# A change to a kernel

A Trainium2 kernel in raw Bass. Each change is traced through the code before it is run; then its result is given, and at the end why.

## The inputs

From the reference program:

~~~python
D_MODEL = 1024
BATCH = 1
SEQ = 512
DEPTH = 1
N_HEADS_A = 8
HEAD_DIM_A = 64
ROT_DIM = HEAD_DIM_A // 4
ROPE_THETA = 500000.0
N_HEADS_IDX = 8
HEAD_DIM_IDX = 64
TOPK_MAX = 256
Q_BLOCK = 128
N_HEADS_R = 4
HEAD_DIM_RK = 128
HEAD_DIM_RV = 256
RET_CHUNK = 128
RET_THETA = 10000.0
D_FF = 2816
NORM_EPS = 1e-6
NEG = -1e30
SPLIT_SIZES = (
    N_HEADS_A * HEAD_DIM_A,
    N_HEADS_A * HEAD_DIM_A,
    N_HEADS_A * HEAD_DIM_A,
    N_HEADS_IDX * HEAD_DIM_IDX,
    HEAD_DIM_IDX,
    N_HEADS_IDX,
    N_HEADS_R * HEAD_DIM_RK,
    N_HEADS_R * HEAD_DIM_RK,
    N_HEADS_R * HEAD_DIM_RV,
    N_HEADS_R * HEAD_DIM_RV,
    D_MODEL,
    D_MODEL,
)
D_IN = sum(SPLIT_SIZES)
D_MIX = D_MODEL
NSA_HEADS = 8
NSA_KV_GROUPS = 2
NSA_HEAD_DIM = 64
NSA_HPG = NSA_HEADS // NSA_KV_GROUPS
CMP_BLOCK = 32
CMP_STRIDE = 16
CMP_HIDDEN = 256
SLC_BLOCK = 64
SLC_TOPK = 8
WINDOW = 512
FORCE_SCORE = 1e4
GLA_HEADS = 4
GLA_DK = 64
GLA_DV = 128
GLA_GATE_RANK = 16
GLA_TAU = 16.0
def setup_inputs(seed=0):
    out = dict(first_inputs(seed))
    for name, value in second_inputs(seed + 1).items():
        if name != "x":
            out[name + "_2"] = value
    return out
def setup_inputs(seed=0):
    import zlib
    import numpy as np
    out = dict(_drawn_inputs(seed))
    spreads = {}
    factors = {'b_ada': 4.107,
     'norm1_w': 7.286,
     'gn_w': 8.0,
     'norm2_w': 7.428,
     'nsa_q_norm_2': 8.0,
     'nsa_k_norm_2': 8.0,
     'cmp_pos_k_2': 8.0,
     'cmp_pos_v_2': 2.724,
     'gla_b_gate_2': 2.895,
     'conv_b_2': 4.06,
     'gla_out_norm_2': 2.957}
    for name, (base, spread) in spreads.items():
        noise = np.random.default_rng([zlib.crc32(name.encode()), seed]).standard_normal(out[name].shape)
        drawn = base * np.exp(spread * noise) if base else spread * noise
        out[name] = __import__('jax').numpy.asarray(drawn.astype(out[name].dtype))
    for name, factor in factors.items():
        out[name] = (out[name] * factor).astype(out[name].dtype)
    return out
~~~

## The kernel

This version passes the check below. Parts that the changes do not touch are left out, as marked.

~~~python
import numpy as np
import concourse.bass as bass
from concourse import mybir
from contextlib import ExitStack
S, D, P, T = 512, 1024, 128, 4
FF = 2816
NEG = -1e30
GONE = -3e38
def const_columns():
    f = np.float32
    p = np.arange(P)
    tri = np.where(p[None, :] <= p[:, None], 0.0, NEG)
# ... lines 13 to 19 left out
    after = (same & (p[:, None] > p[None, :])).astype(f)
# ... lines 21 to 33 left out
    cols = {
# ... lines 35 to 40 left out
    return {k: np.ascontiguousarray(v.reshape(P, -1), dtype=f) for k, v in cols.items()}
def offsets(widths):
    at, out = 0, {}
    for k, n in widths:
        out[k] = (at, n)
        at += n
    return out, at
PRM = [("n1", 8), ("n2", 8), ("an", 8), ("fn", 8), ("c", 8), ("cw", 132), ("cb", 44), ("gq", 64), ("gk", 192),
# ... lines 49 to 58 stand in the diff
    def w_in(names, among=None):
        at = {"ik": 2048, "iq": 1536, "qa": 0, "ka": 512, "va": 1024, "qr": 2120, "kr": 2632, "vr0": 3144, "vr1": 3656,
              "gr0": 4168, "gr1": 4680, "ga0": 5192, "ga1": 5704, "gb0": 6216, "gb1": 6728}
# ... lines 62 to 79 stand in the diff
    block("2kv", "w_in_2", 8, [(512, 512)])
    block("2gqk", "w_in_2", 8, [(1304, 512)])
    block("2nq", "w_in_2", 8, [(0, 512)])
    block("2go", "w_in_2", 8, [(2344, 512)])
    block("2ck", "cmp_w1_k_2", 16, [(0, 256)], 4)
    block("2cv", "cmp_w1_v_2", 16, [(0, 256)], 4)
    for n in (0, 1):
        block(f"2wg{n}", "w_out_2", 4, [(512 * n, 512)], first=4)
    for n in (0, 1):
        block(f"2wn{n}", "w_out_2", 4, [(512 * n, 512)])
    for j in range(11):
        block(f"2up{j}", ("w_up_2", "w_up_2"), 8, [(256 * j, 256), (FF + 256 * j, 256)])
    block("2dn", "w_down_2", 22, [(0, 1024)], 1)
    return plan
class Queue:
    def __init__(self, sem):
        self.sem, self.n, self.ops, self.seen = sem, 0, [], {}
    def wait(self, *producers):
        for p in producers:
# ... lines 99 to 104 left out
            if self.seen.get(sem.name, 0) < v:
                self.seen[sem.name] = v
                self.ops.append((lambda e, sem=sem, v=v: e.wait_ge(sem, v), None, 0))
    def __call__(self, make, *producers, sig=True):
# ... lines 109 to 111 left out
        self.ops.append((make, self.sem if sig else None, 1))
# ... lines 113 to 115 left out
    def dma(self, out, in_, sem, count, *producers):
        self.wait(*producers)
        self.ops.append((lambda e: e.dma_start(out, in_), sem, 16))
        return (sem, count)
# ... lines 120 to 124 left out
class Ring:
    def __init__(self, slots):
        self.slots, self.n, self.free = slots, 0, [None] * len(slots)
    def take(self):
        k = self.n % len(self.slots)
        self.n += 1
        free = self.free[k]
        assert free != "held"
        self.free[k] = "held"
        return k, self.slots[k], free
def program(nc, x_in, cst_in, prm_in, bc_in, brow_in, wst, out):
    f32, f32r = mybir.dt.float32, mybir.dt.float32r
    ALU, ACT, AX = mybir.AluOpType, mybir.ActivationFunctionType, mybir.AxisListType
    MUL, ADD, SUB, MAX = ALU.mult, ALU.add, ALU.subtract, ALU.max
# ... lines 139 to 145 left out
    with ctx:
# ... lines 147 to 158 left out
        PRMT = sb("PRMT", [P, NPRM])
        BC = sb("BC", [P, D])
        G = sb("G", [P, D])
        with nc.sbuf_tensor("EH", [P, 2, S], f32r) as EH, nc.sbuf_tensor("EL", [P, 2, S], f32r) as EL:
            pass
        ACC = sb("ACC", [P, 2, D])
        MC = sb("MC", [P, 32])
# ... lines 166 to 171 left out
        bank = [ctx.enter_context(nc.psum_tensor(f"bank{i}", [P, 512], f32)) for i in range(8)]
        bfree = [None] * 8
        pe, act, dve, sp = (Queue(sem(n)) for n in ("s_pe", "s_act", "s_dve", "s_sp"))
        s_raw = [sem(f"s_raw{i}") for i in range(NR)]
        s_row = [sem(f"s_row{i}") for i in range(2)]
# ... lines 177 to 182 left out
        def W(name, a=0, n=None):
            o, w = PO[name]
            return PRMT[:, o + a:o + (w if n is None else a + n)]
        def A(o, n):
            return AR[:, o:o + n]
        def tt(o, a, b, op, *w):
            return dve(lambda e: e.tensor_tensor(o, a, b, op), *w)
        def ts(o, a, s1, s2, op0, op1, *w):
            if s2 is None:
                return dve(lambda e: e.tensor_scalar(o, a, s1, None, op0), *w)
            return dve(lambda e: e.tensor_scalar(o, a, s1, s2, op0, op1), *w)
        def stt(o, a, s, b, op0, op1, *w):
            return dve(lambda e: e.scalar_tensor_tensor(out=o, in0=a, scalar=s, in1=b, op0=op0, op1=op1), *w)
# ... lines 196 to 199 left out
        def fn(o, a, f, *w, **kw):
            return act(lambda e: e.activation(o, a, f, **kw), *w)
        def acopy(o, a, *w):
            return fn(o, a, ACT.Copy, *w)
        def recip(o, a, *w):
            return dve(lambda e: e.reciprocal(o, a), *w)
# ... lines 206 to 217 left out
        def ring(slots, free=None):
# ... lines 219 to 221 left out
        clock, later, side, pending = [0], [], [], []
# ... lines 223 to 225 left out
        def defer(ticks, f):
            later.append((clock[0] + ticks, f))
# ... lines 228 to 234 left out
        def tick():
# ... lines 236 to 238 left out
            for entry in list(side):
                if clock[0] % entry[1] == 0 and next(entry[0], "end") == "end":
                    side.remove(entry)
        def settle():
            run_due(1 << 30)
        def finish():
            settle()
            for entry in list(side):
                for _ in entry[0]:
                    settle()
                side.remove(entry)
            settle()
        prm = sp.dma(PRMT[:, :], prm_in, s_prm, 16)
        xl = sp.dma(X[:, :, :], x_in.rearrange("(t p) d -> p t d", p=P), s_xin, 16)
        EARLY = CO["dmask"][0]
        cst0 = sp.dma(CST[:, 0:EARLY], cst_in[:, 0:EARLY], s_cst, 16)
        offs, o = [], 0
        for c in chunks:
            offs.append(o)
            o += P * c[4] * sum(n for _, n in c[5])
        offs.append(o)
        state = {"dma": NP, "next": NP}
# ... lines 261 to 264 left out
        def release(v, tok):
            avail.append((v, tok))
# ... lines 267 to 272 left out
        got, acc_ready, acc_seen, acc_free = {}, {}, {}, [None, None]
        def load():
            while state["dma"] < min(len(chunks), state["next"] + NR) and raw_free[state["dma"] % NR] != "held":
                i = state["dma"]
                s, n = i % NR, (offs[i + 1] - offs[i]) // P
                src = wst[offs[i]:offs[i + 1]].rearrange("(p n) -> p n", p=P)
                sp.dma(raw[:, s, 0:n], src, s_raw[s], 16 * ((i - NP) // NR + 1), raw_free[s])
                state["dma"] += 1
        def advance(upto):
            while state["next"] < min(upto, state["dma"]):
                i = state["next"]
                key, k = chunks[i][0:2]
                n = (offs[i + 1] - offs[i]) // P
                s = i % NR
                here = (s_raw[s], 16 * ((i - NP) // NR + 1))
# ... lines 288 to 296 stand in the diff
                elif key in ("2ck", "2cv"):
                    got[i] = (s, n, here)
                    raw_free[s] = "held"
                else:
                    found = slot_for(i)
                    if found is None:
                        return
                    v, free = found
                    a = fn(HI[v][:, 0:n], raw[:, s, 0:n], ACT.Copy, here, free)
                    def rest(i=i, s=s, v=v, n=n, here=here, a=a, free=free):
                        b = tt(LO[v][:, 0:n], raw[:, s, 0:n], HI[v][:, 0:n].bitcast(f32), SUB, here, a, free)
                        raw_free[s] = [a, b]
                        got[i] = (v, n, b)
                        load()
                    pending.append(rest)
                    raw_free[s] = "held"
                state["next"] += 1
                load()
        def ahead(i, n):
            seen = 0
            while i + 1 < len(chunks) and seen < n:
                i += 1
                seen += not chunks[i][0].startswith("ada")
            advance(i + 1)
        def part(key, j):
            i = place[key, j]
# ... lines 323 to 327 left out
            kt = chunks[i][4]
            return HI[v][:, 0:n].rearrange("p (k c) -> p k c", k=kt), LO[v][:, 0:n].rearrange("p (k c) -> p k c", k=kt), t, v
        def whole(key, j):
            ahead(place[key, j], NH - 1)
            s, n, t = got[place[key, j]]
            return raw[:, s, 0:n].rearrange("p (k c) -> p k c", k=chunks[place[key, j]][4]), t, s
        def weights(key, j):
            ahead(place[key, j], NH + 1)
            return part(key, j)
        SC = ST[:, 0:8]
# ... lines 338 to 346 stand in the diff
        def first_sums():
            for i in range(NP):
                g, k = int(chunks[i][0][3:]), chunks[i][1]
                for q in (0, 1):
                    acc_ready[g] = stt(ACC[:, g, :], LAND[i % 4][:, 1024 * q:1024 * q + 1024], SC[:, k + q:k + q + 1], ACC[:, g, :], MUL, ADD,
                                       (s_pre[i % 4], 16 * (i // 4 + 1)), acc_ready[g], silu_c)
                acc_seen[g] = k + 2
                if i == NP - 3:
                    landed = acc_ready[g]
                if i < 4:
                    sp.dma(LAND[i], wst[offs[i + 4]:offs[i + 5]].rearrange("(p n) -> p n", p=P), s_pre[i], 32, acc_ready[g])
            sp.wait(landed)
            load()
        def feature_sum(g, to, b):
            assert acc_seen[g] == 8
            a = ACC[:, g % 2, :]
            for j in range(8):
# ... lines 364 to 369 stand in the diff
            assert acc_seen[g] == 8
            for n in (0, 1):
                t = mm(bank[b[n]][:, :], C("ones"), ACC[:, g % 2, 512 * n:512 * n + 512], True, True,
# ... lines 373 to 378 stand in the diff
            return fn(ss, ss, ACT.Sqrt, a, scale=1.0 / n, bias=C("eps")[0:src.shape[0], :])
        def norm_root(t, rings, ready):
            k, xn, fr = rings[0].take()
            return k, xn, rms(X[:, t, :], D, ST[:, 16 + t:17 + t], xn, ready, fr, cst0)
        def norm_rows(t, root):
            k, xn, r = root
            ss = ST[:, 16 + t:17 + t]
            return k, xn, ts(xn, X[:, t, :], ss, None, MUL, None, recip(ss, ss, r))
        def norm_turn(t, rings, rows, gain, shift, gready, hfree, banks):
            k, xn, ready = rows
            kf, full, fr = rings[1].take()
            x, e, his, los = {}, {}, {}, {}
            for n in (0, 1):
                for j in range(4):
                    q = 4 * n + j
                    x[n] = tr(bank[banks[n]][:, j * P:(j + 1) * P], xn[:, q * P:(q + 1) * P], ready, bfree[banks[n]], cst0, sig=(j == 3))
            rings[0].free[k] = x[1]
            b0, b1 = (bank[b] for b in banks)
            for j in range(4):
                e[0] = fn(full[:, j * P:(j + 1) * P], b0[:, j * P:(j + 1) * P], ACT.Identity, x[0], fr, gready,
                          scale=gain[:, j:j + 1], bias=0.0 if shift is None else shift[:, j:j + 1])
# ... lines 400 to 403 left out
            if shift is not None:
                e[1] = tt(dst[1], dst[1], shift[:, 4:8].unsqueeze(2).broadcast_to([P, 4, P]), ADD, e[1])
# ... lines 406 to 408 left out
            def rest():
                for n in (0, 1):
                    los[n] = tt(Hl[:, 4 * n:4 * n + 4, t * P:(t + 1) * P], dst[n], hi[n].bitcast(f32), SUB, his[n], hfree)
                rings[1].free[kf] = [his[1], los[1]]
                return los[1]
            return rest
        NORM1 = (ring([A(6144 + 1024 * i, 1024) for i in range(4)]), ring([A(10240, 1024), G[:, :]]))
        rows = [norm_rows(t, norm_root(t, NORM1, xl)) for t in range(T)]
        first_sums()
        sh1 = feature_sum(0, MC[:, 0:8], 6)
        s1 = feature_sum(1, MC[:, 8:16], 7)
        m1 = stt(MC[:, 8:16], MC[:, 8:16], 1.0, W("n1"), ADD, MUL, s1, prm)
        cst = sp.dma(CST[:, EARLY:NCST], cst_in[:, EARLY:NCST], s_cst2, 16)
        gn = sp.dma(BC[:, :], bc_in[0], s_bc, 16, m1)
        ready_h = {}
        def norm1(t):
            if t < T:
                ready_h[t] = norm_turn(t, NORM1, rows[t], MC[:, 8:16], MC[:, 0:8], [m1, sh1], None, (4 + 2 * (t % 2), 5 + 2 * (t % 2)))()
        advance(place["iq", 1])
# ... lines 428 to 430 left out
        def tokens(key, nk, width, lhs, ready, evac):
            per = chunks[place[key, 0]][4]
            for j in range(nk // per):
                h, l, w, v = weights(key, j)
                for t in range(T):
                    for q in range(per):
                        k = per * j + q
                        end = k == nk - 1
                        tok = mm3(bank[t][:, 0:width], lhs(k, t), (h[:, q, :], l[:, q, :]), k == 0, end,
                                  w, bfree[t] if k == 0 else None, ready[t], sig=end or (t == T - 1 and q == per - 1))
# ... lines 441 to 445 left out
        def tokens_by_tile(keys, nk, width, lhs, ready, evac, after=lambda t, tok: None, nb=4):
# ... lines 447 to 490 left out
        def turn(srcs, dst, ready, war=None, who=vcopy):
# ... lines 492 to 502 left out
        done = {}
        def note(name, t, tok):
            done.setdefault(name, {})[t] = tok
            return tok
        turns["banks"] = [6, 7]
        ph = everyone()
        iqT = XF[:, 0:2048].rearrange("p (j s) -> p j s", j=4)
        ikT = XF[:, 2048:2560]
        MASK = {1: XF[:, 3456:3712], 2: XF[:, 3072:3456], 3: XF[:, 2560:3072]}
        scored, mask = {}, {}
        TM = ring([A(11264 + 512 * i, 512) for i in range(4)], ph)
        def ev_rope_turn(dst, name):
            def evac(t, b, tok):
# ... lines 516 to 518 left out
                def rest():
                    TM.free[k], e = turn([tmp[:, j * P:(j + 1) * P] for j in range(4)], dst[:, :, t * P:(t + 1) * P], r, ph, acopy)
                    note(name, t, e)
# ... lines 522 to 525 left out
        tokens_by_tile(["iq"], 8, 512, H, ready_h, lambda n, t, b, tok: ev_iq(t, b, tok), lambda t, tok: norm1(t + 2))
        IK = ring([A(13312 + 128 * i, 128) for i in range(4)])
        IW = ST[:, 24:56].rearrange("p (t h) -> p t h", t=4)
        def ev_ik(t, b, tok):
# ... lines 530 to 534 left out
            def rest():
                IK.free[k], e = turn([tmp[:, 0:P]], ikT[:, t * P:(t + 1) * P].unsqueeze(1), d, ph)
                note("ik", t, e)
# ... lines 538 to 545 left out
        ph = everyone()
# ... lines 547 to 554 left out
        def index():
# ... lines 556 to 559 left out
            for i in (1, 2, 3):
                n = (i + 1) * P
                acc = MASK[i]
                for h in range(8):
                    b = 4 + h % 2
                    r0 = 64 * (h % 2)
                    s = mm(bank[b][:, 0:n], iqT[r0:r0 + 64, h // 2, i * P:(i + 1) * P], ikT[r0:r0 + 64, 0:n], True, True,
                           [done["iq"][i]] + [done["ik"][j] for j in range(i + 1)], bfree[b], sig=True)
                    k, rl, fr = RL.take()
                    a = fn(rl[:, 0:n], bank[b][:, 0:n], ACT.Relu, s, fr, scale=0.125)
                    bfree[b] = a
                    w = IW[:, i, h:h + 1]
                    if h == 0:
                        t = ts(acc, rl[:, 0:n], w, None, MUL, None, a, ph)
                    else:
                        t = stt(acc, rl[:, 0:n], w, acc, MUL, ADD, a, t)
                    RL.free[k] = t
                    yield
                scored[i] = tt(acc[:, i * P:n], acc[:, i * P:n], C("cm", 384, 128), ADD, t, cst)
        def choose():
            M8 = Ring([ST[:, 8:16], ST[:, 56:64]])
            for i in (1, 2, 3):
                acc = MASK[i]
                while i not in scored:
                    yield
                t = scored[i]
                for r in range(16):
                    k, m8, _ = M8.take()
                    t = dve(lambda e, m8=m8, acc=acc: e.max(m8, acc), t)
                    t = dve(lambda e, m8=m8, acc=acc: e.match_replace(out=acc, in_to_replace=m8, in_values=acc, imm_value=GONE), t)
                    M8.free[k] = t
                    yield
                mask[i] = ts(acc, acc, -2e38, NEG, ALU.is_gt, MUL, t)
# ... lines 593 to 595 left out
        Y = A(6144, 4096).rearrange("p (t c) -> p t c", t=4)
        RS = A(10240, 1024).rearrange("p (h e) -> p h e", h=4)
        TA, TX = ring([A(11264 + 512 * i, 512) for i in range(3)], ph), ring([A(12800, 512)], ph)
        def rope_full(t, b, tok):
# ... lines 600 to 606 left out
            e = tt(tmp, tmp, tm2, ADD, a)
            TX.free[k2] = e
            return k, tmp, e, a
        def ev_qr(t, b, tok):
            k, tmp, r, bk = rope_full(t, b, tok)
            def rest():
                TA.free[k], e = turn([tmp[:, h * P:(h + 1) * P] for h in range(4)], qrT[:, :, t * P:(t + 1) * P], r, None, acopy)
                note("qr", t, e)
            defer(2, rest)
            return bk
        def ev_kr(t, b, tok):
            k, tmp, r, bk = rope_full(t, b, tok)
            kd = C("kdec").unsqueeze(2).broadcast_to([P, 4, P])
            d = note("krd", t, tt(krd[:, t, :].rearrange("p (h d) -> p h d", h=4), tmp.rearrange("p (h d) -> p h d", h=4), kd, MUL, r))
            def rest():
                x, e = turn([tmp[:, h * P:(h + 1) * P] for h in range(4)], krT[:, :, t * P:(t + 1) * P], r, None, acopy)
                TA.free[k] = [x, d]
                note("kr", t, e)
# ... lines 625 to 631 stand in the diff
            tokens(f"vr{n}", 8, 512, H, ready_h, lambda t, b, tok, n=n: note(f"vr{n}", t, acopy(Y[:, t, 512 * n:512 * n + 512], b, tok, ph)))
        settle()
        assert len(scored) == 3
        turns["banks"] = [6]
        ph = everyone()
        TM = ring([A(11264 + 512 * i, 512) for i in range(4)], ph)
        qaT = AF[:, 0:4, :]
        kaT = XF[:, 0:2048].rearrange("p (j s) -> p j s", j=4)
        va = A(4096, 2048).rearrange("p (t c) -> p t c", t=4)
        INR = ring([A(13312 + 256 * i, 256) for i in range(2)], ph)
        QD = ring([G[:, 256 * i:256 * i + 256] for i in range(2)], ph)
        NRM = ring([G[:, 512 + 256 * i:768 + 256 * i] for i in range(2)], ph)
        STAT = ST[:, 576:640]
        def retention():
            r_tok = {}
            for t in range(T):
                sl = slice(t * P, (t + 1) * P)
                for hp in (0, 1):
                    hs = (2 * hp, 2 * hp + 1)
                    pc = slice(256 * hp, 256 * hp + 256)
                    for i, h in enumerate(hs):
                        x = mm(bank[4][:, i * P:(i + 1) * P], krT[:, h, sl], qrT[:, h, sl], True, True, done["kr"][t], done["qr"][t], bfree[4], sig=(i == 1))
# ... lines 654 to 656 left out
                    if t > 0:
                        kq, qd, frq = QD.take()
                        q1 = tt(qd.rearrange("p (h s) -> p h s", h=2), qrT[:, 2 * hp:2 * hp + 2, sl],
                                C("qdec")[:, pc].rearrange("p (h s) -> p h s", h=2), MUL, frq, done["qr"][t], cst)
                    yield
                    yield
                    vd = done[f"vr{hp}"][t]
                    for i, h in enumerate(hs):
                        o = bank[7][:, 256 * i:256 * i + 256]
                        x = mm(o, inn[:, i * P:(i + 1) * P], Y[:, t, 256 * h:256 * h + 256], True, t == 0, i1, vd, bfree[7], sig=(t == 0))
# ... lines 667 to 669 left out
                    bfree[7] = "held"
# ... lines 671 to 673 left out
                    if t < 3:
                        for i, h in enumerate(hs):
                            x = mm(bank[5][:, 256 * i:256 * i + 256], krd[:, t, h * P:(h + 1) * P], Y[:, t, 256 * h:256 * h + 256], True, True,
                                   done["krd"][t], vd, bfree[5], sig=(i == 1))
                        for i, h in enumerate(hs):
# ... lines 679 to 681 left out
                            else:
                                cd = float(np.exp(np.float64(128.0) * np.log(1.0 - 2.0 ** (-5.0 - h))))
                                r_tok[h] = stt(RS[:, h, :], RS[:, h, :], cd, u, MUL, ADD, x, o_tok)
# ... lines 685 to 690 left out
                    yield
                    z = recip(STAT[:, 18:20], STAT[:, 16:18], z)
                    for i, h in enumerate(hs):
                        kk, nrm, frn = NRM.take()
                        y = ts(nrm, bank[7][:, 256 * i:256 * i + 256], STAT[:, 12 + 2 * i:13 + 2 * i], STAT[:, 18 + i:19 + i], SUB, MUL, z, frn)
                        bfree[7] = y
                        y = tt(Y[:, t, 256 * h:256 * h + 256], nrm, BC[:, 256 * h:256 * h + 256], MUL, y, gn, u_tok)
# ... lines 698 to 703 stand in the diff
        after_retention = []
        def ev_va(t, b, tok):
            if not after_retention:
                finish()
                after_retention.append(everyone())
            return note("va", t, acopy(va[:, t, :], b, tok, after_retention[0]))
        tokens("va", 8, 512, H, ready_h, ev_va)
        settle()
        mods = {}
        def modulation(name, make):
# ... lines 714 to 721 stand in the diff
            def scores(u):
                st[u] = []
                for p in units[u]["parts"]:
                    b = sbanks[cnt["s"] % len(sbanks)]
                    cnt["s"] += 1
                    n = p["n"]
                    s = mm(bank[b][:, 0:n], p["q"], p["k"], True, True, p["ready"], bfree[b], sig=True)
# ... lines 729 to 731 left out
                    t = dve(lambda e, sc=sc, b=b, n=n, p=p, sm=sm: e.tensor_tensor_reduce(
                        out=sc, in0=bank[b][:, 0:n], in1=p["mask"], scale=1.0, scalar=GONE, op0=ADD, op1=MAX,
                        accum_out=sm[:, 0:1]), s, fr, fs, p["mready"]())
                    bfree[b] = t
                    t = ts(sm[:, 1:2], sm[:, 0:1], -0.125, None, MUL, None, t)
                    st[u].append((p, kq, sc, ks, sm, t))
            def exps(u):
                for j, (p, kq, sc, ks, sm, t) in enumerate(st[u]):
                    t = fn(sc, sc, ACT.Exp, t, scale=0.125, bias=sm[:, 1:2], accum_out=sm[:, 2:3])
                    st[u][j] = (p, kq, sc, ks, sm, t)
            def scale(u):
                for j, (p, kq, sc, ks, sm, t) in enumerate(st[u]):
                    t = recip(sm[:, 2:3], sm[:, 2:3], t)
                    if p["coef"] is not None:
                        t = tt(sm[:, 2:3], sm[:, 2:3], p["coef"], MUL, t, p["cready"])
                    t = ts(sc, sc, sm[:, 2:3], None, MUL, None, t)
                    small.free[ks] = t
                    st[u][j] = (p, kq, sc, t)
            def turn_part(u, j):
# ... lines 751 to 758 left out
                e = bfree[b] = acopy(pT[:, 0:nb * P], bank[b][:, 0:nb * P], x, fp)
                st[u][j] = [(p["v"](kb), pT[:, kb * P:(kb + 1) * P], [e, p["vready"]], kp if kb == nb - 1 else None) for kb in range(nb)]
            def values(u):
# ... lines 762 to 771 left out
                bfree[ob] = "held"
# ... lines 773 to 780 left out
            for u in range(n + 4):
# ... lines 782 to 784 left out
                if 2 <= u < n + 2:
                    scale(u - 2)
# ... lines 787 to 792 left out
                if u >= 4:
                    values(u - 4)
                    last = units[u - 4]
                    if last["head"] == 7:
                        while not last["ready_extra"]():
                            yield
                        close(last["tile"], last["extra"]())
                yield
        units = []
        for i in range(T):
            n = (i + 1) * P
            for h in range(8):
                r0 = 64 * (h % 2)
                units.append({"tile": i, "head": h, "extra": lambda: [], "ready_extra": lambda: True, "parts": [{
                    "q": qaT[r0:r0 + 64, h // 2, i * P:(i + 1) * P], "k": kaT[r0:r0 + 64, h // 2, 0:n], "n": n,
                    "mask": C("cm", 384, 128) if i == 0 else MASK[i], "mready": lambda i=i: cst if i == 0 else mask[i],
                    "ready": [done["qa"][i]] + [done["ka"][j] for j in range(i + 1)], "coef": None,
                    "v": lambda kb, h=h: va[:, kb, 64 * h:64 * h + 64], "vready": [done["va"][j] for j in range(i + 1)]}]})
        def att_out(i, b, tok):
            src = b[:, :].rearrange("p (j q) -> p j q", j=4)
            hi, lo = Ah[:, :, i * P:(i + 1) * P], Al[:, :, i * P:(i + 1) * P]
            a = fn(hi, src, ACT.Copy, tok)
            return note("att", i, tt(lo, src, hi.bitcast(f32), SUB, tok, a))
        ph = everyone()
        SCR = ring([A(2048 + 512 * i, 512) for i in range(4)] + [A(10240, 512), A(10752, 512), XF[:, 2048:2560]], ph)
        PT = ring([BC[:, 0:512], BC[:, 512:1024], A(12288, 512), A(12800, 512)], ph)
# ... lines 819 to 835 stand in the diff
        sga = A(0, 4096).rearrange("p (t c) -> p t c", t=4)
        sgb = X
        late = {}
        def ev_gate(key, n, dst):
            def evac(t, b, tok):
                if "ph" not in late:
                    finish()
                    late["ph"] = everyone()
                    late["fw"] = sp.dma(BC[:, :], bc_in[1], s_bc, 32, late["ph"])
                return note(key, t, fn(dst[:, t, 512 * n:512 * n + 512], b, ACT.Sigmoid, tok, late["ph"]))
            return evac
        for key, n, dst in (("ga0", 0, sga), ("ga1", 1, sga), ("gb0", 0, sgb)):
            tokens(key, 8, 512, H, ready_h, ev_gate(key, n, dst))
        ready_y = {}
        def after_gb(t, tok):
            def rest():
                for n in (0, 1):
                    _, e = turn_pair(Y[:, t, 512 * n:512 * n + 512], 4 * n, t, done[f"y{n}"][t], tok)
# ... lines 854 to 859 stand in the diff
                return note(f"ma{n}", t, tt(s, b, s, MUL, tok, done[f"ga{n}"][t]))
# ... lines 861 to 867 stand in the diff
            note(f"m{n}", t, tt(a, a, s, ADD, z, done[f"ma{n}"][t]))
            return z
        ready_m, x_again = {}, {}
        def after_rp(t, tok):
            x_again[t] = sp.dma(X[:, t, :], x_in[t * P:(t + 1) * P, :], s_x[t], 16, done["m0"][t], done["m1"][t])
            def rest():
                for n in (0, 1):
                    _, e = turn_pair(sga[:, t, 512 * n:512 * n + 512], 4 * n, t, done[f"m{n}"][t], tok)
                ready_m[t] = e
            defer(1, rest)
        tokens("rp0", 8, 512, H, ready_y, lambda t, b, tok: ev_r(0, t, b, tok))
        tokens_by_tile(["rp1"], 8, 512, H, ready_y, lambda n, t, b, tok: ev_r(1, t, b, tok), after_rp)
        ph = everyone()
# ... lines 881 to 883 left out
        ready_h = {}
        def ev_o(n, t, b, tok):
            k, tmp, fr = TO.take()
            z = tt(tmp, b, G[:, 512 * n:512 * n + 512], MUL, tok, fr, mods["g1"])
            xs = X[:, t, 512 * n:512 * n + 512]
            TO.free[k] = note(f"x{n}", t, tt(xs, xs, tmp, ADD, z, x_again[t]))
            return z
        def normed_soon(t, rings, ready, gain, shift, gready, tok):
            root, rows = norm_root(t, rings, ready), []
            defer(1, lambda: rows.append(norm_rows(t, root)))
            def rest():
                lo = norm_turn(t, rings, rows[0], gain, shift, gready, tok, (4 + 2 * (t % 2), 5 + 2 * (t % 2)))
                defer(1, lambda: ready_h.__setitem__(t, lo()))
# ... lines 897 to 910 stand in the diff
                        early[k] = tt(EL[:, k, :], ACTV[:, k, :], EH[:, k, :].bitcast(f32), SUB, a)
                if j == 0:
                    ahead(place[prefix + "0", 0], NH + 1)
                tok = {}
                for a, n in halves:
                    last = a + n == S
                    if a:
                        settle()
                    for c in range(4):
                        h, l, w, v = part(prefix + "0", c) if j == 0 else weights(f"{prefix}{j}", c)
                        for m in (0, 2, 1, 3):
                            ms = slice(m * P, (m + 1) * P)
                            for q in range(2):
                                k = 2 * c + q
                                x = mm3(bank[m][:, a:a + n], (h[:, q, ms], l[:, q, ms]), (Hh[:, k, a:a + n], Hl[:, k, a:a + n]), k == 0, k == 7,
                                        w, bfree[m] if k == 0 and a == 0 else None, [ready[t] for t in range(a // P, (a + n) // P)],
                                        sig=last and q == 1 and (c == 3 or m == 3))
                            tok[m] = x
                            if k == 7 and last and m >= 2:
                                bfree[m - 2], bfree[m] = unit(2 * j + m - 2, bank[m - 2], bank[m], tok[m - 2], tok[m])
                        if last:
                            release(v, x)
                            if j == 0:
                                ahead(place[prefix + "0", 3], NH + 2)
                        tick()
            return x
        def down(key, ready, war, evac, after):
            pfree, sready = {}, {}
            def split(k):
# ... lines 940 to 943 left out
                a = fn(Hh[:, s, :], ACTV[:, k, :], ACT.Copy, ready[k], pfree.get(s), war)
                def rest(free=pfree.get(s)):
                    sready[k] = tt(Hl[:, s, :], ACTV[:, k, :], Hh[:, s, :].bitcast(f32), SUB, a, free, war)
                pending.append(rest)
            def product(k, t, n, sig):
                h, l, w, v = part(key, k)
# ... lines 950 to 957 left out
            for k in range(16):
                weights(key, k)
# ... lines 960 to 964 left out
                release(part(key, k)[3], x)
# ... lines 966 to 968 left out
            ahead(place[key, 16], NH + 1)
            split(20)
            split(21)
            for t in range(T):
                for k in range(16, 22):
                    for n in (0, 1):
                        x = product(k, t, n, n == 1)
                    if t == T - 1:
                        release(part(key, k)[3], x)
                        ahead(place[key, 21], NH + 2)
# ... lines 979 to 982 left out
        ph = everyone()
        SGR = ring([A(11264 + 512 * i, 512) for i in range(4)], ph)
        ff = {}
        def unit1(k, bg, bu, tg, tu):
            s, tmp, fr = SGR.take()
            a = fn(tmp, bg[:, :], ACT.Silu, tg, fr)
# ... lines 989 to 995 stand in the diff
            k, tmp, fr = SGR.take()
            z = tt(tmp, b[:, :], G[:, 512 * n:512 * n + 512], MUL, tok, fr, mods["g2"])
            xs = X[:, t, 512 * n:512 * n + 512]
            SGR.free[k] = note(f"xd{n}", t, tt(xs, xs, tmp, ADD, z))
            return z
        def after_d(t, tok):
# ... lines 1002 to 1007 left out
            roots, rows = [], []
            def between():
                x3 = stt(X[:, t, :], X[:, t, :], ss, BC[:, :], MUL, MUL, recip(ss, ss, r), late["fw"])
                s2 = ST[:, 16 + t:17 + t]
                roots.append((k, sq, rms(X[:, t, :], D, s2, sq, x3, cst0)))
            def rest():
                lo = norm_turn(t, NORM3, rows[0], W("an"), None, prm, tok, (2 * t, 2 * t + 1))
                defer(1, lambda: ready_h.__setitem__(t, lo()))
            defer(3, between)
            defer(6, lambda: rows.append(norm_rows(t, roots[0])))
            defer(9, rest)
        down("dn", ff, utok, ev_d, after_d)
# ... lines 1020 to 1029 left out
        E1 = ACC[:, 0, :].rearrange("p (t c) -> p t c", t=4)
        E2 = ACC[:, 1, :].rearrange("p (t c) -> p t c", t=4)
        dec = ST[:, 32:48].rearrange("p (j c) -> p j c", j=2)
        def norm_rope(dst, src, heads, gain, c, s, ss, tmp, *w):
            p = src.shape[0]
            a = fn(tmp, src, ACT.Square, *w)
            b = rsum(ss, tmp, ADD, a)
            b = fn(ss, ss, ACT.Sqrt, b, scale=1.0 / 64, bias=C("eps")[0:p, :])
            b = recip(ss, ss, b)
            f = tt(dst, src, ss.unsqueeze(2).broadcast_to([p, heads, 64]), MUL, b, *w)
            b = tt(dst, dst, gain.unsqueeze(1).broadcast_to([p, heads, 64]), MUL, f, prm)
            return rope(dst, heads, c, s, b, cst), f
        def keys(kb, sq, dup, dst, ready, gain, name):
# ... lines 1043 to 1045 left out
            a, got_ = fn(sq, kb, ACT.Square, ready), {}
            def root():
                b = rsum(ss, sq.rearrange("p (n d) -> p n d", d=64), ADD, a)
                got_["r"] = fn(ss, ss, ACT.Sqrt, b, scale=1.0 / 64, bias=C("eps"))
            def scale():
                b = recip(ss, ss, got_["r"])
                b = tt(n8, n8, ss.unsqueeze(2).broadcast_to([P, 8, 64]), MUL, b)
                b = tt(n8, n8, gain.unsqueeze(1).broadcast_to([P, 8, 64]), MUL, b, prm)
# ... lines 1054 to 1065 left out
            def rest():
                for u in (0, 1):
                    b, x = turned([dup[:, P * (2 * (2 * u + v) + g):P * (2 * (2 * u + v) + g + 1)] for g in (0, 1) for v in (0, 1)], got_["q"])
                    bfree[b] = e = acopy(dst[:, :, 256 * u:256 * u + 256], bank[b][:, :].rearrange("p (g q) -> p g q", g=2), x, ph)
                    note(name, 2 * u, e)
                    note(name, 2 * u + 1, e)
# ... lines 1072 to 1077 left out
        ph = everyone()
        turns["banks"] = [6]
        T0 = ring([A(7776 + 512 * i, 512) for i in range(8)], ph)
        def ev_kw(t, b, tok):
# ... lines 1082 to 1085 left out
            if t == T - 1:
                s = fn(A(1536, 96), A(1536, 96), ACT.Sigmoid, e)
                done["gt"] = [s] * T
                def rest():
                    bb = turn_bank()
                    for i in range(T):
                        x = tr(bank[bb][0:16, i * P:(i + 1) * P], AFF[:, 2048 + 16 * i:2064 + 16 * i], e, bfree[bb], cst0, sig=(i == T - 1))
                    z = bfree[bb] = vcopy(glT[0:16, :], bank[bb][0:16, :], x, ph)
                    done["gl"] = [z] * T
# ... lines 1095 to 1136 left out
        def ev_kv(t, b, tok):
# ... lines 1138 to 1146 left out
            def rest(i, n):
                bb, x = turned([tmp[:, 256 * i:256 * i + P], tmp[:, 256 * i + P:256 * i + 256]], e)
                src = bank[bb][:, 0:256].rearrange("p (g a l c) -> p l g a c", g=2, l=8, c=2)
                for par in (0, 1):
                    r = slice(64 * par, 64 * par + 64)
                    for half in (0, 1):
                        n0, n1 = max(8 * t - half, 0), min(8 * t + 8 - half, 31)
                        a0 = n0 + half - 8 * t
                        pv = W("pe" + n, 8 * half, 8)[r, :].unsqueeze(2).unsqueeze(3).broadcast_to([64, 8, 2, n1 - n0])
                        z = tt(FULL[n][r, 8 * half:8 * half + 8, :, n0:n1], src[r, :, :, a0:a0 + n1 - n0, par], pv, ADD, x, ph, prm)
                bfree[bb] = z
                cready[n].append(z)
                if n == "v":
                    T3.free[k] = x
# ... lines 1161 to 1165 left out
        def ev_gqk(t, b, tok):
# ... lines 1167 to 1169 left out
            def rest():
                _, e = turn([E1[:, t, 0:P], E1[:, t, P:256]], qtT[:, :, t * P:(t + 1) * P], q1, ph, acopy)
                note("qt", t, e)
# ... lines 1173 to 1180 left out
        ph = everyone()
# ... lines 1182 to 1185 left out
        def linear():
            cur = None
            sfree = {}
            for t in range(T):
# ... lines 1190 to 1201 left out
                for c in (0, 1):
# ... lines 1203 to 1205 left out
                    rows = slice(64 * c, 64 * c + 64)
# ... lines 1207 to 1259 left out
        def ev_nq(t, b, tok):
# ... lines 1261 to 1270 left out
            def scale():
# ... lines 1272 to 1275 left out
            def rest():
                T2.free[k], e = turn([tmp[:, j * P:(j + 1) * P] for j in range(4)], qT[:, :, t * P:(t + 1) * P], got_["q"], ph, acopy)
                note("nq", t, e)
# ... lines 1279 to 1283 left out
        def ev_go(t, b, tok):
# ... lines 1285 to 1287 left out
            if t == T - 1:
                finish()
                for i, (k, tmp, c_) in enumerate(gates):
                    z = fn(tmp, tmp, ACT.Silu, c_)
                    T2.free[k] = y = tt(sgo[:, i, :], sgo[:, i, :], tmp, MUL, z, done["gla"][i])
                    def rest(i=i, y=y):
                        ready_g[i] = turn_pair(sgo[:, i, :], 4, i, y, tok)[1]
# ... lines 1295 to 1299 left out
        ph = everyone()
# ... lines 1301 to 1411 left out
        ph = everyone()
        NORM4 = (ring([A(2144 + 1024 * i, 1024) for i in range(2)], ph), ring([A(4192 + 1024 * i, 1024) for i in range(2)], ph))
        ready_h = {}
# ... lines 1415 to 1437 left out
        utok = up("2up", ready_h, unit2)
# ... lines 1439 to 1446 left out
        sp.wait((s_out, outs[0]))
# ... lines 1448 to 1460 left out
def lay_out(inp):
    def cols(v):
        return np.ascontiguousarray(v.reshape(-1, P).T)
    def rows(v):
# ... lines 1465 to 1467 left out
    prm = {
# ... lines 1469 to 1475 left out
    prm = np.concatenate([prm[k].reshape(P, n) for k, n in PRM], 1)
    bc = np.stack([rows(inp["gn_w"]), rows(inp["final_norm_w"])])
    parts = []
    for _, _, w, k, kt, cr in weight_plan():
# ... lines 1480 to 1499 left out
~~~

## The check

Each version is built for the chip and then run in the instruction-level simulator with its race detector on. The run must end, and the outputs must be finite and agree with the reference within bounds. A version can fail by a data race, a semaphore race, a deadlock, NaN or inf, wrong values, a read of memory that it has not written, or a refusal by the build. The simulator fills memory that was never written with NaN and refuses most reads of bytes that still belong to an earlier tile. The race detector takes semaphore waits and drains, with what follows from them, as order. Queue order serves between TensorE's matmuls and transposes, except in the row-tile case below; on another engine it does not order a compute instruction's write after an earlier compute instruction's read, whatever the distance. It also counts as data races, when nothing orders them, two engines on one PSUM bank and 32-partition quadrant, reads included; two matmuls from different row tiles of one tiling mode into one bank and quadrant; and two Pool instructions in which different Q7 cores both read or both write the same 16 partitions, the cores being counted from each operand's start partition. A wait on an engine's compute instruction covers its earlier compute instructions. Most reads of SBUF or PSUM bytes last written under another tensor's name are refused, padding included.

## Change 1, to the kernel above

~~~diff
--- before.py
+++ after.py
@@ -49,10 +49,10 @@
        ("go", 128), ("bg", 256), ("w2k", 128), ("w2v", 128), ("wg", 256), ("pek", 16), ("pev", 16)]
 def weight_plan():
     plan = []
-    def block(key, w, rows, cols, kt=2, first=0, among=None):
+    def block(key, w, rows, cols, kt=2, first=0, among=None, start=0):
         for j, k in enumerate(range(first, first + rows, kt)):
             plan.append((key, j, w, k, min(kt, first + rows - k), cols))
-            if among:
+            if among and j >= start:
                 plan.append(among.pop(0))
     def ada(groups, kt):
         return [(f"ada{g}", k, "w_ada", k, kt, [(g * 1024, 1024)]) for g in groups for k in range(0, 8, kt)]
@@ -62,18 +62,18 @@
         for n in names.split():
             block(n, "w_in", 8, [(at[n], 72 if n == "ik" else 512)], 8 if n == "ik" else 2, among=among)
     plan += ada((0, 1), 2)
-    w_in("iq ik qr kr vr0")
-    w_in("vr1 qa ka va", ada((2, 3), 1))
-    w_in("gr0 gr1")
-    w_in("ga0 ga1 gb0 gb1", ada((4, 5), 1))
+    w_in("iq ik qr kr vr0 vr1 qa ka va gr0 gr1")
+    w_in("ga0 ga1 gb0 gb1", ada((2, 3), 1))
     for n in (0, 1):
         block(f"ap{n}", "w_attn_proj", 4, [(512 * n, 512)])
+    among = ada((4,), 1)
     for n in (0, 1):
-        block(f"rp{n}", "w_ret_proj", 8, [(512 * n, 512)])
+        block(f"rp{n}", "w_ret_proj", 8, [(512 * n, 512)], among=among, start=2 * (1 - n))
     for n in (0, 1):
-        block(f"wo{n}", "w_out", 8, [(512 * n, 512)])
+        block(f"wo{n}", "w_out", 8, [(512 * n, 512)], among=among)
+    among = ada((5,), 1)
     for j in range(11):
-        block(f"up{j}", ("w_ffn_gate", "w_ffn_up"), 8, [(256 * j, 256), (256 * j, 256)])
+        block(f"up{j}", ("w_ffn_gate", "w_ffn_up"), 8, [(256 * j, 256), (256 * j, 256)], among=among if j > 1 else None)
     block("dn", "w_ffn_down", 22, [(0, 1024)], 1)
     block("2gv", "w_in_2", 8, [(1816, 512)])
     block("2kw", "w_in_2", 8, [(1024, 280), (2328, 16)])
@@ -288,9 +288,6 @@
                 if key.startswith("ada"):
                     g = int(key[3:])
                     acc = ACC[:, g % 2, :]
-                    if k == 0:
-                        m = dve(lambda e, acc=acc: e.memset(acc, 0.0), acc_free[g % 2])
-                        acc_ready[g] = sp.dma(ACC[0:1, g % 2, :], brow_in[g:g + 1, :], s_row[g % 2], 16 * (g // 2 + 1), m)
                     acc_ready[g] = stt(acc, raw[:, s, 0:n], SC[:, k:k + 1], acc, MUL, ADD, here, acc_ready[g], silu_c)
                     acc_seen[g] = k + 1
                     raw_free[s] = acc_ready[g]
@@ -338,9 +335,11 @@
         silu_c = fn(SC, W("c"), ACT.Silu, prm)
         LAND = [A(0, 2048), A(2048, 2048), A(4096, 2048), A(11264, 2048)]
         land_free = [None] * 4
-        for g in (0, 1):
-            acc_ready[g] = sp.dma(ACC[0:1, g, :], brow_in[g:g + 1, :], s_row[g], 16,
-                                  dve(lambda e, g=g: e.memset(ACC[:, g, :], 0.0)))
+        def open_sum(g):
+            m = dve(lambda e: e.memset(ACC[:, g % 2, :], 0.0), acc_free[g % 2])
+            acc_ready[g] = sp.dma(ACC[0:1, g % 2, :], brow_in[g:g + 1, :], s_row[g % 2], 16 * (g // 2 + 1), m)
+        open_sum(0)
+        open_sum(1)
         for i in range(NP):
             if i < 4:
                 sp.dma(LAND[i], wst[offs[i]:offs[i + 1]].rearrange("(p n) -> p n", p=P), s_pre[i], 16)
@@ -364,6 +363,8 @@
                 t = mm(bank[b][:, j:j + 1], a[:, j * P:(j + 1) * P], C("ones", 0, 1), True, True,
                        acc_ready[g], bfree[b], cst0, sig=(j == 7))
             acc_free[g % 2] = t
+            if g + 2 < 6:
+                defer(3, lambda: open_sum(g + 2))
             bfree[b] = vcopy(to, bank[b][:, 0:8], t)
             return bfree[b]
         def row_sum(g, to, war, b):
@@ -373,6 +374,8 @@
                        acc_ready[g], bfree[b[n]], cst0, sig=True)
                 bfree[b[n]] = e = vcopy(to[:, 512 * n:512 * n + 512], bank[b[n]][:, :], t, war)
             acc_free[g % 2] = t
+            if g + 2 < 6:
+                defer(3, lambda: open_sum(g + 2))
             return e
         def rms(src, n, ss, scratch, *w):
             a = fn(scratch, src, ACT.Square, *w, accum_out=ss)
@@ -625,7 +628,7 @@
             defer(2, rest)
             return bk
         side.append([index(), 1])
-        side.append([choose(), 1])
+        side.append([choose(), 2])
         tokens("qr", 8, 512, H, ready_h, ev_qr)
         tokens("kr", 8, 512, H, ready_h, ev_kr)
         for n in (0, 1):
@@ -698,6 +701,9 @@
                         NRM.free[kk] = y
                     note(f"yr{hp}", t, y)
                     yield
+                    if hp:
+                        yield
+                        yield
         side.append([retention(), 1])
         tokens("qa", 8, 512, H, ready_h, ev_rope_turn(qaT, "qa"))
         tokens("ka", 8, 512, H, ready_h, ev_rope_turn(kaT, "ka"))
@@ -714,8 +720,6 @@
             def f():
                 mods[name] = make()
             return f
-        defer(2, modulation("g1", lambda: row_sum(2, G, after_retention[0], (6, 7))))
-        defer(4, modulation("sh2", lambda: feature_sum(3, MC[:, 16:24], 6)))
         def attention(units, out_done, sbanks, tbanks, obanks, pt, scr):
             small = ring([ST[:, 592 + 3 * i:595 + 3 * i] for i in range(8)], everyone())
             st, cnt = {}, {"s": 0, "t": 0}
@@ -819,17 +823,15 @@
         TG = ring([A(512 * i, 512) for i in range(4)], ph)
         side.append([attention(units, att_out, [4, 5], [6], [7], PT, SCR), 1])
         for n in (0, 1):
-            held = []
-            def ev_g(t, b, tok, n=n, held=held):
+            def ev_g(t, b, tok, n=n):
                 k, tmp, fr = TG.take()
-                a = acopy(tmp, b, tok, fr)
-                held.append((t, k, tmp, a))
-                if t == T - 1:
-                    for t, k, tmp, c in held:
-                        z = fn(tmp, tmp, ACT.Silu, c)
-                        y = Y[:, t, 512 * n:512 * n + 512]
-                        TG.free[k] = note(f"y{n}", t, tt(y, y, tmp, MUL, z, done[f"yr{n}"][t]))
-                return a
+                y = Y[:, t, 512 * n:512 * n + 512]
+                a = fn(tmp, b, ACT.Tanh, tok, fr, scale=0.5)
+                z = stt(y, b, 0.5, y, MUL, MUL, a, done[f"yr{n}"][t])
+                def rest():
+                    TG.free[k] = note(f"y{n}", t, stt(y, tmp, 1.0, y, ADD, MUL, a, z))
+                defer(2 + t, rest)
+                return z
             tokens(f"gr{n}", 8, 512, H, ready_h, ev_g)
         settle()
         turns["banks"] = [4, 5, 6, 7]
@@ -854,6 +856,8 @@
                 ready_y[t] = e
             defer(1, rest)
         tokens_by_tile(["gb1"], 8, 512, H, ready_h, lambda n, t, b, tok: ev_gate("gb1", 1, sgb)(t, b, tok), after_gb)
+        defer(2, modulation("g1", lambda: row_sum(2, G, late["ph"], (6, 7))))
+        defer(4, modulation("sh2", lambda: feature_sum(3, MC[:, 16:24], 6)))
         for n in (0, 1):
             def ev_a(t, b, tok, n=n):
                 s = sga[:, t, 512 * n:512 * n + 512]
@@ -861,7 +865,6 @@
             tokens(f"ap{n}", 4, 512, lambda k, t: (Ah[:, k, t * P:(t + 1) * P], Al[:, k, t * P:(t + 1) * P]),
                    [done["att"][t] for t in range(T)], ev_a)
         settle()
-        defer(2, modulation("m2", lambda: stt(MC[:, 24:32], MC[:, 24:32], 1.0, W("n2"), ADD, MUL, feature_sum(4, MC[:, 24:32], 7), prm)))
         def ev_r(n, t, b, tok):
             s, a = sgb[:, t, 512 * n:512 * n + 512], sga[:, t, 512 * n:512 * n + 512]
             z = tt(s, b, s, MUL, tok, done[f"gb{n}"][t])
@@ -897,14 +900,16 @@
             defer(3, rest)
         def after_wo(t, tok):
             normed_soon(t, NORM2, [done["x0"][t], done["x1"][t]], MC[:, 24:32], MC[:, 16:24], [mods["m2"], mods["sh2"]], tok)
+        defer(4, modulation("m2", lambda: stt(MC[:, 24:32], MC[:, 24:32], 1.0, W("n2"), ADD, MUL, feature_sum(4, MC[:, 24:32], 7), prm)))
         tokens_by_tile(["wo0"], 8, 512, H, ready_m, lambda n, t, b, tok: ev_o(0, t, b, tok))
         tokens_by_tile(["wo1"], 8, 512, H, ready_m, lambda n, t, b, tok: ev_o(1, t, b, tok), after_wo)
-        defer(12, modulation("g2", lambda: row_sum(5, G, [done[f"x{n}"][t] for n in (0, 1) for t in range(T)], (6, 7))))
         ACTV = A(0, 11264).rearrange("p (k s) -> p k s", k=22)
         early = {}
-        def up(prefix, ready, unit):
+        def up(prefix, ready, unit, fourth=lambda: None):
             for j in range(11):
                 halves = ((0, 256), (256, 256)) if j == 0 else ((0, 512),)
+                if j == 6:
+                    fourth()
                 if j == 10:
                     for k in (0, 1):
                         a = fn(EH[:, k, :], ACTV[:, k, :], ACT.Copy, ff[k], acc_read)
@@ -989,7 +994,7 @@
             SGR.free[s] = ff[k] = tt(ACTV[:, k, :], tmp, bu[:, :], MUL, a, tu, ph)
             return a, ff[k]
         acc_read = acc_free
-        utok = up("up", ready_h, unit1)
+        utok = up("up", ready_h, unit1, modulation("g2", lambda: row_sum(5, G, [done[f"x{n}"][t] for n in (0, 1) for t in range(T)], (6, 7))))
         NORM3 = (ring([A(1024 * i, 1024) for i in range(4)]), ring([A(8192 + 1024 * i, 1024) for i in range(3)]))
         ready_h = {}
         def ev_d(t, n, b, tok):
~~~

### Trace

1. The diff, in order.
- `weight_plan`: `block` gains `start`. The ada chunks of groups 2 to 5 move to ga/gb, to rp/wo, and to up2/up3.
- `advance`: the memset and bias DMA at `k == 0` go.
- `open_sum(g)`: memset of `ACC[:, g % 2]`, then a DMA on `s_row[g % 2]`. It is called for 0 and 1, and deferred 3 ticks after `feature_sum` or `row_sum`.
- `choose()` is stepped every second tick. Retention gets two more yields when `hp` is 1.
- g1, sh2, m2 and g2 are issued later (G, MC, banks 6 and 7). `up` gains `fourth` at `j == 6`.
- `ev_g`: Tanh on ScalarE and two `stt` in place of copy, Silu and multiply. It touches TG, Y and banks 0 to 3.

2. Plan counts. `ada((2, 3), 1)` has 16 entries, and ga0, ga1, gb0, gb1 have 4 chunks each, so 16 pops. Group 4 has 8 entries: rp0 with `start=2` pops at j = 2 and 3, rp1 pops 4, wo0 pops 2, and wo1 finds an empty, false list. Group 5 has 8: up2 pops 4 and up3 pops 4. All rows are used exactly once. The host packs `parts` from the same `weight_plan()`, so offsets agree.

3. Is a sum opened before its first chunk? Groups 0 and 1 open at once; `acc_free` is `[None, None]` by then. `feature_sum(0)` and `(1)` defer `open_sum(2)` and `open_sum(3)` by 3 ticks, which fall in the iq work, while the first ada2 chunk sits behind ga0 chunk 0. `g` is the parameter of each call, so the late lambda sees the right value. For group 4, `row_sum(2)` comes 2 ticks into ap0 and `open_sum(4)` 3 later, at about tick 5.

4. Can `advance` reach ada4 k=0 before that? Counted from ap0 chunk 0, the order is ap0,1, ap1,0, ap1,1, rp0,0, rp0,1, rp0,2, then ada4. Each weight chunk needs its own split slot through `slot_for`, which returns None when none is free, and `advance` then returns. Reaching ada4 from ap0,0 would need seven weight chunks split together. The number of slots is not printed. The `start=2` offset puts two more weight chunks in front; nothing printed shows an early arrival. Group 5 opens at about tick 7 and its first chunk lies behind up2 chunk 0, far later.

5. Tick rate, needed for the defers. `tokens` hides its tick line. `index()` yields at least 24 times, period 1, and `assert len(scored) == 3` holds after qr, kr, vr0 and vr1, which have 16 chunks in all; `settle` does not step `side`. So ticks come more often than once per chunk, consistent with one per tile: 16 per 4-chunk product, 8 per ap product.

6. `open_sum` ordering. The memset waits `acc_free[g % 2]`, the PE token of the last reader, and that matmul waited `acc_ready[g]`. The bias DMA waits the memset, and the first `stt` waits the DMA through `acc_ready[g]`. Semaphore values: group 2 uses 32 and group 4 uses 48 on `s_row[0]`, groups 3 and 5 the same on `s_row[1]`. Each increment follows a DVE memset queued behind the wait for the previous value. No two increments can meet one wait.

7. Are all eight chunks summed at each use? g1 runs in ap0, whose first weight lies after ada3 k=7, so both sums are complete. m2 is due 4 ticks after wo0 begins; ada4 k=7 lies between wo0 chunks 1 and 2, and the tile-by-tile product needs all four chunks to finish its first tile. `after_wo` reads `mods["m2"]` in wo1, after wo0's ticks. g2 at `j == 6` follows up2 and up3. The asserts `acc_seen[g] == 8` hold.

8. G and banks. `row_sum(2)` writes G after `late["ph"]`, taken after `finish()` in the first gate evacuation; G's last use, the QD and NRM rings, ended with retention. `bfree[6]` and `bfree[7]` order the banks, and `finish()` ended attention, so 7 is no longer "held". `row_sum(5)` waits the x tokens, which follow every G read. In `up`, banks 0 to 3 belong to the product, so 6 and 7 are apart.

9. ACC under EH. Does the write of EH at `j == 10` miss the moved read of ACC? `acc_read = acc_free` is the same list object; `row_sum(5)` at `j == 6` replaces element 1 before `j == 10` passes the list. The ScalarE write of EH therefore waits the new PE token. EH is written before EL's computation reads it.

10. `choose` at half rate: about 48 rounds now run into the retention phase. It touches MASK (XF 2560 to 3712), ST 8:16 and 56:64. kaT is XF 0 to 2048 and STAT starts at 576, so they are disjoint. `ev_va` calls `finish()`, which drains both generators before attention asks for `mask[i]`. The retention yields only stretch the same order; `finish()` covers the tail before va overwrites `A(4096, 2048)`.

11. `ev_g` values: z = 0.5·b·y, then (tanh(b/2) + 1)·z = y·b·sigmoid(b), which is silu(b)·y. Legality: the first `stt` has one PSUM input (b) and one SBUF input; the Trainium skill's PSUM page allows at most one PSUM tensor input on VectorE. ScalarE reads the bank first; `z` waits `a`, so the two engines never share the bank. `return z` frees the bank after both.

12. `ev_g` slots. `rest` waits `a` and `z`, a semaphore for the same-engine read-after-write, and frees TG afterwards. Could gr1 take a held slot? The longest defer is 5 ticks and the slot returns 16 ticks later, so no. `k`, `tmp`, `y`, `t` are locals of each call. The `settle()` after gr1 notes `y1` before `after_gb` reads it, and before sga overwrites `A(0, ...)`, further guarded by `late["ph"]`.

13. Weighing. No fault is found in the printed lines. The riskiest new access is the VectorE read of the gr bank beside ScalarE's Tanh read; `stt(..., a, done[...])` orders it. Second is EH over ACC, closed by the aliased `acc_free` list. What stays open is the unseen slot count in step 4. The forecast is that the version passes.

Verdict before the run: it passes the check (chance of passing: 87 in 100).

### Result

The version passed the check.

## Why change 1 passed

A near version failed with a data race:

~~~text
PsumBankConflict: PSUM bank conflict (core 0): Activation READ(bank0) and the earlier DVE READ(bank0) both use PSUM bank 0, partitions 0-31, and nothing orders them: the earlier instruction is DVE instruction #478 and engine Activation is only synchronized with DVE instructions through #471.
Prior Instruction I-3822 : DVE TensorTensor wait:S[s_pe]>=179 out=[dt.float32@AR_set+6144:[[13952, 128], [1, 512]]] in=[dt.float32@AR_set+6144:[[13952, 128], [1, 512]], dt.float32@bank0_set:[[512, 128], [1, 512]]] op=AluOpType.mult  update:S[s_dve]++1
[cut]
~~~

From that version to this one (the hunks that bear on the fault; 7 others are left out):

~~~diff
--- before.py
+++ after.py
@@ -824,11 +827,10 @@
                 k, tmp, fr = TG.take()
                 y = Y[:, t, 512 * n:512 * n + 512]
-                a = fn(tmp, b, ACT.Exp, tok, fr, scale=-1.0)
-                z = tt(y, y, b, MUL, tok, done[f"yr{n}"][t])
+                a = fn(tmp, b, ACT.Tanh, tok, fr, scale=0.5)
+                z = stt(y, b, 0.5, y, MUL, MUL, a, done[f"yr{n}"][t])
                 def rest():
-                    r = recip(tmp, tmp, ts(tmp, tmp, 1.0, None, ADD, None, a))
-                    TG.free[k] = note(f"y{n}", t, tt(y, y, tmp, MUL, r, z))
+                    TG.free[k] = note(f"y{n}", t, stt(y, tmp, 1.0, y, ADD, MUL, a, z))
                 defer(2 + t, rest)
-                return [a, z]
+                return z
             tokens(f"gr{n}", 8, 512, H, ready_h, ev_g)
         settle()
~~~

The easiest place to break was `ev_g`. ScalarE reads the gr product's PSUM bank with `a = fn(tmp, b, ACT.Tanh, tok, fr, scale=0.5)`, and VectorE reads the same `b`. The line that keeps it right is `z = stt(y, b, 0.5, y, MUL, MUL, a, done[f"yr{n}"][t])`: its producer `a` makes DVE wait for the activation. `return z` then frees the bank after both reads.

The near version had `z = tt(y, y, b, MUL, tok, done[f"yr{n}"][t])`. It waited on the matmul and on `yr`, but not on `a`, so the two reads of one bank had no order.

The message fits: a DVE TensorTensor, `op=AluOpType.mult`, reads bank0 and writes AR at 6144, which is `Y[:, 0, 0:512]`, the tile t = 0, n = 0. The Activation read is not printed as an instruction; it is likely the Exp of that tile.

The deciding rule is in the check and the message: two engines on one bank and 32-partition quadrant conflict, reads included. The Trainium skill's PSUM page also counts ScalarE-read with VectorE-read as a collision. Returning `[a, z]` ordered only the bank's next user.

On a chip. No chip run of this version is shown, and a pass in the simulator leaves that open.

The trace in hindsight. The forecast was right. Step 11 decided it: "`z` waits `a`, so the two engines never share the bank", and step 13 named that line as the riskiest access. Step 4 rested on the unprinted slot count; steps 3, 5 and 12 rested on unprinted tick lines for their tick counts. The pass settles, for the simulator, the doubts over an early first chunk of group 4 and over reuse of TG slots. Recounted: 16 entries for groups 2 and 3, then 2 + 4 + 2 for group 4 and 4 + 4 for group 5; `s_row` values 32 and 48; seven weight chunks from ap0 chunk 0 through rp0 chunk 2.

To carry over. When an evacuation is changed so that ScalarE and VectorE both read one PSUM bank, check that the second read waits on the first. A token list returned to free the bank orders only the bank's next user.
